# Order of Pool's work in the expert-gate loop, and per-bank credits for the PSUM banks of the expert down projection

A Trainium2 kernel in raw Bass, reviewed for correctness before it was run.

## The reference

~~~python
import math
import jax, jax.numpy as jnp
from jax import lax
import numpy as np
D_MODEL = 2048
BATCH = 1
SEQ = 512
DEPTH = 1
CHUNK = 64
EPS = 1e-6
SSM_WIDTH = D_MODEL // 4
SSM_GROUP = 16
SSM_GROUPS = SSM_WIDTH // SSM_GROUP
SSM_STATE = 64
MLSTM_WIDTH = D_MODEL - SSM_WIDTH
MLSTM_HEADS = 4
MLSTM_HEAD_DIM = MLSTM_WIDTH // MLSTM_HEADS
CONV_WIDTH = 4
PEER_HEADS = 8
PEER_QUERY_DIM = 256
PEER_NKEYS = 128
PEER_TOPK = 16
PEER_EXPERTS = PEER_NKEYS * PEER_NKEYS
PEER_TOKEN_BLOCK = 128
IN_SPLITS = (SSM_WIDTH, MLSTM_WIDTH, MLSTM_WIDTH, MLSTM_HEADS, MLSTM_HEADS, D_MODEL, D_MODEL)
IN_WIDTH = sum(IN_SPLITS)
IN_OFFSETS = tuple(int(o) for o in np.cumsum(IN_SPLITS)[:-1])
kernel_name = 'hybrid_s5_mlstm_peer_block'
def rmsnorm(x, g):
    xf = x.astype(jnp.float32)
    y = xf * lax.rsqrt(jnp.mean(xf * xf, axis=-1, keepdims=True) + EPS)
    return (y * g.astype(jnp.float32)).astype(x.dtype)
def s5_branch(u, lam_re, lam_im, log_dt, b_re, b_im, c_re, c_im, d_skip, w_glu):
    bsz, seq, _ = u.shape
    f32 = jnp.float32
    uf = u.astype(f32).reshape(bsz, seq, SSM_GROUPS, SSM_GROUP)
    lam = lax.complex(lam_re.astype(f32), lam_im.astype(f32))
    dt = jnp.exp(log_dt.astype(f32))[:, None]
    a_bar = jnp.exp(lam * dt)
    b_bar = ((a_bar - 1.0) / lam)[..., None] * lax.complex(b_re.astype(f32), b_im.astype(f32))
    bu = jnp.einsum('gph,bsgh->bsgp', b_bar, uf.astype(jnp.complex64))
    a_full = jnp.broadcast_to(a_bar, bu.shape)
    def combine(left, right):
        a_l, b_l = left
        a_r, b_r = right
        return a_r * a_l, a_r * b_l + b_r
    _, states = lax.associative_scan(combine, (a_full, bu), axis=1)
    c = lax.complex(c_re.astype(f32), c_im.astype(f32))
    y = jnp.real(jnp.einsum('ghp,bsgp->bsgh', c, states)) + d_skip.astype(f32).reshape(SSM_GROUPS, SSM_GROUP) * uf
    y = jax.nn.gelu(y.reshape(bsz, seq, SSM_WIDTH)).astype(u.dtype)
    val, gate = jnp.split(y @ w_glu, 2, axis=-1)
    return val * jax.nn.sigmoid(gate)
def causal_conv(x, w, b):
    seq = x.shape[1]
    xp = jnp.pad(x, ((0, 0), (CONV_WIDTH - 1, 0), (0, 0)))
    out = b
    for j in range(CONV_WIDTH):
        out = out + xp[:, j:j + seq] * w[j]
    return out
def _to_chunks(t):
    b, s = t.shape[:2]
    t = t.reshape((b, s // CHUNK, CHUNK) + t.shape[2:])
    t = jnp.swapaxes(t, 2, 3)
    return jnp.moveaxis(t, 1, 0)
def mlstm_chunkwise(q, k, v, i_pre, logf):
    bsz, seq, nh, dk = q.shape
    dv = v.shape[-1]
    f32 = jnp.float32
    causal = jnp.tril(jnp.ones((CHUNK, CHUNK), dtype=bool))
    def step(carry, inp):
        c_prev, n_prev, m_prev = carry
        qc, kc, vc, ic, fc = inp
        bcum = jnp.cumsum(fc, axis=-1)
        log_w = bcum[..., :, None] - bcum[..., None, :] + ic[..., None, :]
        log_w = jnp.where(causal, log_w, -jnp.inf)
        log_inter = bcum + m_prev[..., None]
        m_t = jnp.maximum(log_inter, jnp.max(log_w, axis=-1))
        w = jnp.exp(log_w - m_t[..., None])
        inter = jnp.exp(log_inter - m_t)
        sw = jnp.einsum('bhtd,bhsd->bhts', qc, kc) * w
        num = jnp.einsum('bhts,bhse->bhte', sw, vc) + inter[..., None] * jnp.einsum('bhed,bhtd->bhte', c_prev, qc)
        den = jnp.sum(sw, axis=-1) + inter * jnp.einsum('bhd,bhtd->bht', n_prev, qc)
        h = num / jnp.maximum(jnp.abs(den), jnp.exp(-m_t))[..., None]
        b_last = bcum[..., -1]
        m_new = m_t[..., -1]
        w_end = jnp.exp(b_last[..., None] - bcum + ic - m_new[..., None])
        decay = jnp.exp(b_last + m_prev - m_new)
        c_new = decay[..., None, None] * c_prev + jnp.einsum('bhs,bhse,bhsd->bhed', w_end, vc, kc)
        n_new = decay[..., None] * n_prev + jnp.einsum('bhs,bhsd->bhd', w_end, kc)
        return (c_new, n_new, m_new), h
    init = (jnp.zeros((bsz, nh, dv, dk), f32), jnp.zeros((bsz, nh, dk), f32), jnp.zeros((bsz, nh), f32))
    xs = (_to_chunks(q), _to_chunks(k), _to_chunks(v), _to_chunks(i_pre), _to_chunks(logf))
    _, hs = lax.scan(step, init, xs)
    hs = jnp.swapaxes(jnp.moveaxis(hs, 0, 1), 2, 3)
    return hs.reshape(bsz, seq, nh, dv)
def mlstm_branch(xm, z, i_raw, f_raw, conv_w, conv_b, w_q, w_k, w_v, b_i, b_f, mh_gain, skip, w_proj):
    bsz, seq, _ = xm.shape
    f32 = jnp.float32
    heads = lambda t: t.reshape(bsz, seq, MLSTM_HEADS, MLSTM_HEAD_DIM)
    xc = jax.nn.silu(causal_conv(xm, conv_w, conv_b))
    q = jnp.einsum('bshd,hde->bshe', heads(xc), w_q).astype(f32)
    k = (jnp.einsum('bshd,hde->bshe', heads(xc), w_k) * MLSTM_HEAD_DIM ** -0.5).astype(f32)
    v = jnp.einsum('bshd,hde->bshe', heads(xm), w_v).astype(f32)
    i_pre = (i_raw + b_i).astype(f32)
    logf = jax.nn.log_sigmoid((f_raw + b_f).astype(f32))
    h = mlstm_chunkwise(q, k, v, i_pre, logf)
    h = jax.nn.sigmoid(heads(z).astype(f32)) * h
    mu = jnp.mean(h, axis=-1, keepdims=True)
    var = jnp.mean(jnp.square(h - mu), axis=-1, keepdims=True)
    h = ((h - mu) * lax.rsqrt(var + EPS)).reshape(bsz, seq, MLSTM_WIDTH)
    h = h * mh_gain.astype(f32) + skip.astype(f32) * xc.astype(f32)
    return h.astype(xm.dtype) @ w_proj
def peer(h, w_query, key1, key2, expert_u, expert_v):
    bsz, seq, d = h.shape
    n_tok = bsz * seq
    hk = PEER_HEADS * PEER_TOPK
    t = h.reshape(n_tok, d)
    qr = (t @ w_query).reshape(n_tok, PEER_HEADS, PEER_QUERY_DIM)
    q1, q2 = jnp.split(qr, 2, axis=-1)
    s1 = jnp.einsum('thd,hnd->thn', q1, key1).astype(jnp.float32)
    s2 = jnp.einsum('thd,hnd->thn', q2, key2).astype(jnp.float32)
    v1, i1 = lax.top_k(s1, PEER_TOPK)
    v2, i2 = lax.top_k(s2, PEER_TOPK)
    cand = (v1[..., :, None] + v2[..., None, :]).reshape(n_tok, PEER_HEADS, PEER_TOPK * PEER_TOPK)
    cand_idx = (i1[..., :, None] * PEER_NKEYS + i2[..., None, :]).reshape(n_tok, PEER_HEADS, PEER_TOPK * PEER_TOPK)
    top_s, pos = lax.top_k(cand, PEER_TOPK)
    experts = jnp.take_along_axis(cand_idx, pos, axis=-1)
    gates = jax.nn.softmax(top_s, axis=-1).astype(h.dtype)
    def block(args):
        tb, eb, gb = args
        u = jnp.take(expert_u, eb, axis=0)
        act = jax.nn.gelu(jnp.einsum('ted,td->te', u, tb)) * gb
        vv = jnp.take(expert_v, eb, axis=0)
        return jnp.einsum('te,ted->td', act, vv)
    nb = n_tok // PEER_TOKEN_BLOCK
    out = lax.map(block, (t.reshape(nb, PEER_TOKEN_BLOCK, d),
                          experts.reshape(nb, PEER_TOKEN_BLOCK, hk),
                          gates.reshape(nb, PEER_TOKEN_BLOCK, hk)))
    return out.reshape(bsz, seq, d)
def setup_inputs(seed: int = 0) -> dict:
    key = jax.random.key(seed)
    keys = jax.random.split(key, 40)
    cnt = [0]
    f32 = jnp.float32
    def nk():
        cnt[0] += 1
        return keys[cnt[0] - 1]
    def nrm(shape, scale):
        return jax.random.normal(nk(), shape, f32) * scale
    L = DEPTH
    G, P, H = SSM_GROUPS, SSM_STATE, SSM_GROUP
    hd = MLSTM_HEAD_DIM
    half = PEER_QUERY_DIM // 2
    return {
        'x': nrm((BATCH, SEQ, D_MODEL), 1.0),
        'norm1_g': 1.0 + nrm((L, D_MODEL), 0.02),
        'w_in': nrm((L, D_MODEL, IN_WIDTH), D_MODEL ** -0.5),
        'lam_re': -0.5 + nrm((L, G, P), 0.01),
        'lam_im': jnp.pi * jnp.arange(P, dtype=f32) + nrm((L, G, P), 0.01),
        'log_dt': jax.random.uniform(nk(), (L, G), f32, math.log(1e-3), math.log(1e-1)),
        'b_re': nrm((L, G, P, H), (2 * H) ** -0.5),
        'b_im': nrm((L, G, P, H), (2 * H) ** -0.5),
        'c_re': nrm((L, G, H, P), (2 * P) ** -0.5),
        'c_im': nrm((L, G, H, P), (2 * P) ** -0.5),
        'd_skip': nrm((L, SSM_WIDTH), 1.0),
        'w_glu': nrm((L, SSM_WIDTH, 2 * D_MODEL), SSM_WIDTH ** -0.5),
        'conv_w': nrm((L, CONV_WIDTH, MLSTM_WIDTH), 0.5),
        'conv_b': nrm((L, MLSTM_WIDTH), 0.02),
        'w_q': nrm((L, MLSTM_HEADS, hd, hd), hd ** -0.5),
        'w_k': nrm((L, MLSTM_HEADS, hd, hd), hd ** -0.5),
        'w_v': nrm((L, MLSTM_HEADS, hd, hd), hd ** -0.5),
        'b_i': nrm((L, MLSTM_HEADS), 0.1),
        'b_f': jnp.linspace(3.0, 6.0, MLSTM_HEADS, dtype=f32) + nrm((L, MLSTM_HEADS), 0.1),
        'mh_gain': 1.0 + nrm((L, MLSTM_WIDTH), 0.02),
        'mlstm_skip': 1.0 + nrm((L, MLSTM_WIDTH), 0.02),
        'w_mlstm_out': nrm((L, MLSTM_WIDTH, D_MODEL), MLSTM_WIDTH ** -0.5),
        'w_out': nrm((L, D_MODEL, D_MODEL), D_MODEL ** -0.5),
        'norm2_g': 1.0 + nrm((L, D_MODEL), 0.02),
        'w_query': nrm((L, D_MODEL, PEER_HEADS * PEER_QUERY_DIM), D_MODEL ** -0.5),
        'key1': nrm((L, PEER_HEADS, PEER_NKEYS, half), half ** -0.5),
        'key2': nrm((L, PEER_HEADS, PEER_NKEYS, half), half ** -0.5),
        'expert_u': nrm((L, PEER_EXPERTS, D_MODEL), D_MODEL ** -0.5),
        'expert_v': nrm((L, PEER_EXPERTS, D_MODEL), (PEER_HEADS * PEER_TOPK) ** -0.5),
        'norm_f_g': 1.0 + nrm((D_MODEL,), 0.02),
    }
def reference(x, norm1_g, w_in, lam_re, lam_im, log_dt, b_re, b_im, c_re, c_im, d_skip, w_glu,
              conv_w, conv_b, w_q, w_k, w_v, b_i, b_f, mh_gain, mlstm_skip, w_mlstm_out, w_out,
              norm2_g, w_query, key1, key2, expert_u, expert_v, norm_f_g):
    h = x
    for l in range(DEPTH):
        hn = rmsnorm(h, norm1_g[l])
        proj = hn @ w_in[l]
        u_ssm, xm, z, i_raw, f_raw, g_a, g_b = jnp.split(proj, IN_OFFSETS, axis=-1)
        y_a = s5_branch(u_ssm, lam_re[l], lam_im[l], log_dt[l], b_re[l], b_im[l],
                        c_re[l], c_im[l], d_skip[l], w_glu[l])
        y_b = mlstm_branch(xm, z, i_raw, f_raw, conv_w[l], conv_b[l], w_q[l], w_k[l], w_v[l],
                           b_i[l], b_f[l], mh_gain[l], mlstm_skip[l], w_mlstm_out[l])
        merged = jax.nn.sigmoid(g_a) * y_a + jax.nn.sigmoid(g_b) * y_b
        h = h + merged @ w_out[l]
        h = h + peer(rmsnorm(h, norm2_g[l]), w_query[l], key1[l], key2[l], expert_u[l], expert_v[l])
    return rmsnorm(h, norm_f_g)
_drawn_inputs = setup_inputs
def setup_inputs(seed=0):
    import zlib
    import numpy as np
    out = dict(_drawn_inputs(seed))
    spreads = {}
    factors = {'lam_re': 64.0,
     'lam_im': 40.656,
     'log_dt': 42.48,
     'b_re': 55.344,
     'b_im': 56.032,
     'c_re': 55.68,
     'c_im': 56.568,
     'conv_b': 3.374,
     'b_i': 200.0,
     'mh_gain': 17.695,
     'mlstm_skip': 31.009,
     'norm2_g': 26.517,
     'norm_f_g': 23.239}
    for name, (base, spread) in spreads.items():
        noise = np.random.default_rng([zlib.crc32(name.encode()), seed]).standard_normal(out[name].shape)
        drawn = base * np.exp(spread * noise) if base else spread * noise
        out[name] = __import__('jax').numpy.asarray(drawn.astype(out[name].dtype))
    for name, factor in factors.items():
        out[name] = (out[name] * factor).astype(out[name].dtype)
    return out
~~~

## The kernel before

This version passed the check below.

Parts that the change does not touch are left out, as marked.

~~~python
from contextlib import ExitStack
import numpy as np
import concourse.bass as bass
from concourse import mybir
ALU = mybir.AluOpType
ACT = mybir.ActivationFunctionType
AX_X = mybir.AxisListType.X
F32 = mybir.dt.float32
F32R = mybir.dt.float32r
I32 = mybir.dt.int32
U32 = mybir.dt.uint32
P = 128
T = 512
D = 2048
KC = D // P
SSM_W, ML_W, HEADS, HD = 512, 1536, 4, 384
SC, MC, HC = SSM_W // P, ML_W // P, HD // P
TB = T // P
STATE, GROUP, GROUPS = 64, 16, 32
PH, NKEY, TOPK = 8, 128, 16
EPS = 1e-6
UNIT = 2048
U_SSM, U_XM, U_Z, U_GA, U_GB = 0, 4, 16, 28, 44
U_GLU, U_QKV, U_YB, U_WO = 60, 68, 76, 92
U_HEAD = 108
U_FILL = U_HEAD + 6 * PH
U_GATE = U_FILL + 4
U_LAST = U_GATE + 32
U_DOWN = U_LAST + 4
GROUPS_E = 32
N_FILL, N_GATE, N_LAST = 4 * PH, 4 * PH + 4, 4 * PH + 36
EARLY = (N_LAST + 4) // 4
U_PAIR = U_DOWN + 4 * (EARLY - 1)
N_STREAM = U_PAIR + 8 * (GROUPS_E - EARLY) + 4
O_GLU, O_QKV, O_YB, O_WO, O_UP = 60, 92, 132, 148, 164
V_G1, V_G2, V_GF, V_DSKIP, V_CW, V_CB, V_GAIN, V_SKIP = 0, 16, 32, 48, 52, 100, 112, 124
V_LRE, V_LIM, V_LDT, V_BI, V_BF, N_VEC = 136, 152, 168, 184, 185, 186
LOG2E, LN2_HI, LN2_LO = 1.4426950408889634, 0.693359375, -2.12194440e-4
ROUND = 12582912.0
HALF_PI = (1.5703125, 4.837512969970703125e-4, 7.54978995489188216e-8)
NEG_BIG = -3.0e38
S5_STEPS, ML_STEPS, PK_STEPS, PICK_STEPS = 164, 27, 67, 64
def build(nc, a, out_d):
    ctx = ExitStack()
    with ctx:
# ... lines 46 to 51 left out
        def sem(name):
            return ctx.enter_context(nc.semaphore(name))
# ... lines 54 to 160 left out
        def bank(name):
            return ctx.enter_context(nc.psum_tensor(name, [P, T], F32))
# ... lines 163 to 169 left out
        spill = nc.dram_tensor("spill", (56, P, T), F32).ap()
        ya_d = nc.dram_tensor("ya_d", (KC, P, T), F32).ap()
        gates_d = nc.dram_tensor("gates_d", (3, HEADS, T), F32).ap()
        h2_d = nc.dram_tensor("h2_d", (P, KC, T), F32).ap()
        up_d = nc.dram_tensor("up_d", (4 * EARLY, P, T), F32).ap()
        g_d = nc.dram_tensor("g_d", (16, P, P, 32), F32).ap()
# ... lines 176 to 214 left out
        gated_done, acthi_done, actlo_done = sem("gated_done"), sem("acthi_done"), sem("actlo_done")
        v_done, v_free = sem("v_done"), sem("v_free")
        fin_done, fin_out = sem("fin_done"), [sem("fin_out0"), sem("fin_out1")]
        dve_step, pool_step = sem("dve_step"), sem("pool_step")
# ... lines 219 to 234 left out
        def _(pool):
# ... lines 236 to 323 left out
                for c in range(HC):
                    pool.wait_ge(pv_free, 3 * h + c + 1)
                    pool.tensor_tensor(hh[:, c, :], hh[:, c, :], sz[:, c, :], ALU.mult).then_inc(hz_done, 1)
                pool.wait_ge(xclo_done, 3 * h + 3)
                for c in range(HC):
                    if c >= 2:
                        pool.wait_ge(hf_done, 3 * h + c - 1)
                    pool.tensor_tensor(xcf[:, c % 2, :], xc_hi[:, 3 * h + c, :].bitcast(F32),
                                       xc_lo[:, 3 * h + c, :].bitcast(F32), ALU.add).then_inc(xs_done, 1)
            pool.wait_ge(hf_done, 12)
            for b in range(2):
                pool.dma_start(yal[:, b, :], ya_d[b]).then_inc(yl_in[b], 16)
                pool.dma_start(sbl[:, b, :], spill[U_GB - U_XM + b]).then_inc(yl_in[b], 16)
            with pool.Fori(1, KC // 2) as p:
                for b in range(2):
                    pool.wait_ge(mt_done, 2 * p + b - 1)
                    pool.dma_start(yal[:, b, :], ya_d[2 * p + b]).then_inc(yl_in[b], 16)
                    pool.dma_start(sbl[:, b, :], spill[U_GB - U_XM + 2 * p + b]).then_inc(yl_in[b], 16)
            for b in range(2):
                pool.dma_start(xres[:, b, :], a["xT"][:, b, :]).then_inc(xr_in[b], 16)
            with pool.Fori(1, KC // 2) as p:
                for b in range(2):
                    pool.wait_ge(proj_free, O_WO + 2 * p + b - 1)
                    pool.dma_start(xres[:, b, :], a["xT"][:, 2 * p + b, :]).then_inc(xr_in[b], 16)
            pool.dma_start(key_raw[:], a["keys"]).then_inc(key_in, 16)
            pool.wait_ge(proj_free, O_UP)
            pool.dma_start(h2_d, h2[:]).then_inc(h2_out, 16)
            def next_lo(m, k):
                nm, nk = (m, 1) if k == 0 else (m + 1, 0)
                pool.wait_ge(hi_done, 2 * nm + nk + 1)
                pool.tensor_tensor(wlo[:, nk, :], raw[:, nk, :], whi[:, nk, :].bitcast(F32), ALU.subtract)\
                    .then_inc(lo_done, 1)
            def indices(hd):
                for r in range(2):
                    pool.wait_ge(eq_done, 2 * hd + r + 1)
                    for tb in range(TB):
                        e = eqs[r][:, tb * TOPK:(tb + 1) * TOPK, :]
                        last = pool.tensor_tensor(
                            e, e, i12[:, r, tb, :].unsqueeze(1).to_broadcast([P, TOPK, TOPK]), ALU.mult)
                    last.then_inc(eqm_done, 1)
            def head_lo(hd, units):
                for n in units:
                    next_lo(U_HEAD // 2 + 3 * hd + n // 2, n % 2)
            head_lo(0, range(6))
            with pool.Fori(1, PH) as hd:
                head_lo(hd, (0, 1))
                indices(hd - 1)
                head_lo(hd, (2, 3, 4, 5))
            next_lo(U_FILL // 2, 0)
            indices(PH - 1)
            for jj in (1, 2, 3):
                next_lo((U_FILL + jj) // 2, jj % 2)
            pool.wait_ge(glo_done, 1)
            lo_cols = gate_lo[:].rearrange("p (n w) -> p n w", w=8)
            def hot_low(n, b):
                pool.wait_ge(hotj_done, n + 1)
                pool.tensor_tensor(hot_jl[:, b, :, :], hot_j[:, b, :, :],
                                   lo_cols[:, n, :].unsqueeze(2).to_broadcast([P, 8, P]), ALU.mult)\
                    .then_inc(hotl_done, 1)
            with pool.Fori(0, 16) as r:
                for s in range(2):
                    for q in range(2):
                        hot_low(4 * r + 2 * s + q, q)
                        if q == 0:
                            next_lo(U_GATE // 2 + r, s)
            pool.wait_ge(hot_used, 4 + 128)
            pool.dma_start(h2[:], h2_d).then_inc(h2_in, 16)
            for s in range(2):
                pool.wait_ge(gst_out[s], 16 * 8)
            gg_src = g_d.rearrange("n i (g j) t -> g i n (j t)", j=4)
            for k in range(2):
                pool.wait_ge(up_out[k], 16)
                pool.dma_start(gl[:, k, :], up_d[k]).then_inc(up_in[k], 16)
            pool.dma_start(gg[:, 0, :, :], gg_src[0]).then_inc(g_in, 16)
            pool.wait_ge(g_in, 16)
            pool.dma_start(gg[:, 1, :, :], gg_src[1]).then_inc(g_in, 16)
            for k in range(2):
                pool.wait_ge(actlo_done, k + 1)
                pool.dma_start(gl[:, k, :], up_d[2 + k]).then_inc(up_in[k], 16)
            for k in range(2):
                pool.wait_ge(up_out[k], 16 * 2 * EARLY)
            with pool.Fori(1, EARLY) as g:
                for jj in range(4):
                    pool.wait_ge(actlo_done, 4 * g + jj - 1)
                    pool.dma_start(gl[:, jj % 2, :], up_d[4 * g + jj]).then_inc(up_in[jj % 2], 16)
                    if jj == 1:
                        pool.wait_ge(g_in, 16 * g + 16)
                        pool.wait_ge(gated_done, 4 * g)
                        pool.dma_start(gg[:, (g + 1) % 2, :, :], gg_src[g + 1]).then_inc(g_in, 16)
            with pool.Fori(EARLY, GROUPS_E - 1) as g:
                pool.wait_ge(g_in, 16 * g + 16)
                pool.wait_ge(gated_done, 4 * g)
                pool.dma_start(gg[:, (g + 1) % 2, :, :], gg_src[g + 1]).then_inc(g_in, 16)
            with pool.Fori(0, KC // 2) as p:
                for b in range(2):
                    pool.wait_ge(fin_done, 2 * p + b + 1)
                    pool.dma_start(out_d[:, 2 * p + b, :], fin[:, b, :]).then_inc(fin_out[b], 16)
            for b in range(2):
                pool.wait_ge(fin_out[b], 16 * 8)
        @block.scalar
        def _(act):
            def met():
                act.wait_ge(const_done, 4)
            def split_hi(m, k, free=None):
                act.wait_ge(raw_in[k], 16 * m + 16)
                if free is not None:
                    act.wait_ge(*free)
                act.activation(whi[:, k, :], raw[:, k, :], ACT.Copy).then_inc(hi_done, 1)
            def next_hi(m, k, free):
                nm, nk = (m, 1) if k == 0 else (m + 1, 0)
                split_hi(nm, nk, free)
            def squares(r, src):
                for d in range(KC):
                    if 16 * r + d >= 2:
                        act.wait_ge(ssq_done, 16 * r + d - 1)
                    if r == 0 and d % 4 == 0:
                        act.wait_ge(x_in[d // 4], 16)
                    act.activation(sq[:, d % 2, :], src[:, d, :], ACT.Square).then_inc(sq_done, 1)
                act.wait_ge(ms_done, r + 1)
                act.activation(rs[:], ms[:], ACT.Sqrt).then_inc(rt_done, 1)
            act.wait_ge(const_done, 4)
            act.activation(ones_r[:], ones[:], ACT.Copy).then_inc(onesr_done, 1)
            squares(0, x)
            split_hi(0, 0)
            with act.Fori(0, KC) as d:
                met()
                act.wait_ge(xn_done, d + 1)
                act.activation(hn_hi[:, d, :], x[:, d, :], ACT.Copy).then_inc(ahi_done, 1)
# ... lines 452 to 583 left out
                ups(hd)
            for jj in range(4):
                next_hi((U_FILL + jj) // 2, jj % 2, (proj_done, O_UP + N_FILL + jj))
                stored_up((N_FILL + jj) // 2, jj % 2)
                if jj == 1:
                    softmax_exp(PH - 1)
                if jj == 2:
                    for v in range(3):
                        act.wait_ge(tr_done, v + 1)
                        act.activation(gate_hi[:] if v == 0 else slot_t[:, v - 1, :], (dn, pv[0], pv[1])[v][:],
                                       ACT.Copy).then_inc(trc_done, 1)
            act.wait_ge(trc_done, 3)
            act.sem_inc(gps_free, 4)
            with act.Fori(0, 8) as r2:
                for s2 in range(2):
                    block_no = 2 * r2 + s2
                    m = U_GATE // 2 + block_no
                    act.wait_ge(gst_out[s2], 16 * r2)
                    for s in range(2):
                        next_hi(m, s, (proj_done, O_UP + N_GATE + 2 * block_no + s))
                        for b in range(4 * s, 4 * s + 4):
                            act.wait_ge(hot_used, 4 + 8 * block_no + b + 1)
                            act.activation(gst[:, s2, :, 4 * b:4 * b + 4],
                                           vo[b % 4][:].rearrange("p (t j) -> p j t", t=4), ACT.Copy)\
                                .then_inc(gps_free, 1)
                        stored_up(N_GATE // 2 + block_no, s)
                    act.wait_ge(gps_free, 4 + 8 * block_no + 8)
                    act.dma_start(g_d[block_no], gst[:, s2, :, :]).then_inc(gst_out[s2], 16)
            def act_high(g, par, jj):
                act.activation(act_hi[:, par, jj, :], gl[:, jj % 2, :], ACT.Copy).then_inc(acthi_done, 1)
            for jj in range(4):
                next_hi((U_LAST + jj) // 2, jj % 2, (proj_done, O_UP + N_LAST + jj))
                stored_up((N_LAST + jj) // 2, jj % 2)
                if jj == 2:
                    for j0 in range(4):
                        act.wait_ge(gated_done, j0 + 1)
                        act_high(0, 0, j0)
            with act.Fori(0, EARLY - 1) as g:
                for jj in range(4):
                    m, k = U_DOWN // 2 + 2 * g + jj // 2, jj % 2
                    act.wait_ge(proj_done, O_UP + 4 * EARLY)
                    next_hi(m, k, (v_done, 16 * g + 4 * jj))
                    met()
                    if jj == 0:
                        act.wait_ge(v_done, 16 * g)
                    act.wait_ge(gated_done, 4 * g + jj + 5)
                    act_high(g + 1, (g + 1) % 2, jj)
            with act.Fori(EARLY - 1, GROUPS_E - 1) as g:
                for jj in range(4):
                    m = U_PAIR // 2 + 4 * (g - (EARLY - 1)) + jj
                    split_hi(m, 1, (v_done, 16 * g + 4 * jj))
                    act.wait_ge(proj_done, O_UP + 4 * g + jj + 5)
                    act.wait_ge(actlo_done, 4 * g + jj + 3)
                    act.activation(gl[:, jj % 2, :], mm[jj % 2][:], ACT.Gelu_apprx_tanh).then_inc(proj_free, 1)
                    split_hi(m + 1, 0, (proj_done, O_UP + 4 * g + jj + 5))
                    met()
                    if jj == 0:
                        act.wait_ge(v_done, 16 * g)
                    act.wait_ge(gated_done, 4 * g + jj + 5)
                    act_high(g + 1, (g + 1) % 2, jj)
            for jj in range(3):
                nu = N_STREAM - 4 + jj + 1
                split_hi(nu // 2, nu % 2, (v_done, 16 * (GROUPS_E - 1) + 4 * jj))
            act.wait_ge(v_free, 16 * GROUPS_E)
            squares(2, h2)
        @block.vector
        def _(dve):
            n = [0]
            def step(ins):
                n[0] += 1
                ins.then_inc(dve_step, 1)
                dve.wait_ge(dve_step, n[0])
            def stepper(s, at):
                k = [0]
                def one(ins, wait=True, apart=False):
                    k[0] += 1
                    ins.then_inc(s, 1)
                    if wait:
                        dve.wait_ge(s, at + k[0])
                    if apart:
                        carrier()
                return one, k
            def carrier():
                dve.sem_inc(waited, 1)
            def split_lo(m, k):
                dve.wait_ge(hi_done, 2 * m + k + 1)
                dve.tensor_tensor(wlo[:, k, :], raw[:, k, :], whi[:, k, :].bitcast(F32), ALU.subtract)\
                    .then_inc(lo_done, 1)
            def next_lo(m, k):
                nm, nk = (m, 1) if k == 0 else (m + 1, 0)
                split_lo(nm, nk)
            def newton(one, y, ms_, tmp):
                one(dve.tensor_tensor(tmp, y, y, ALU.mult))
                one(dve.tensor_tensor(tmp, tmp, ms_, ALU.mult))
                one(dve.tensor_scalar(tmp, tmp, -0.5, 1.5, ALU.mult, ALU.add))
                one(dve.tensor_tensor(y, y, tmp, ALU.mult))
            def norm_scale(r):
                dve.wait_ge(ssq_done, KC * (r + 1))
                dve.tensor_scalar(ms[:], st[:], 1.0 / D, EPS, ALU.mult, ALU.add).then_inc(ms_done, 1)
                dve.wait_ge(rt_done, r + 1)
                step(dve.reciprocal(rs[:], rs[:]))
                dve.wait_ge(ms_done, r + 1)
                newton(step, rs[:], ms[:], nt[:])
            def cols(v0, nv):
                return vec[:, v0:v0 + nv].rearrange("p (d o) -> p d o", o=1)
            dve.wait_ge(vec_in, 16)
            norm_scale(0)
            def xn(d):
                dve.scalar_tensor_tensor(x[:, d, :], x[:, d, :], cols(V_G1, KC)[:, d, :], rs[:],
                                         ALU.mult, ALU.mult).then_inc(xn_done, 1)
            def xlo(d):
                dve.wait_ge(ahi_done, d + 1)
                dve.tensor_tensor(hn_lo[:, d, :], x[:, d, :], hn_hi[:, d, :].bitcast(F32), ALU.subtract)\
                    .then_inc(alo_done, 1)
            split_lo(0, 0)
            xn(0)
            with dve.Fori(1, KC) as d:
                xn(d)
                xlo(d - 1)
            xlo(KC - 1)
            for nu in range(SC):
                next_lo(nu // 2, nu % 2)
            C = {}
            def col(name):
                if name not in C:
                    C[name] = len(C)
                return cw[:, C[name], :]
# ... lines 711 to 804 left out
            with dve.Fori(U_XM // 2, U_Z // 2) as m:
                for k in range(2):
                    next_lo(m, k)
            gi, g1, g2, gf = (gt[0:HEADS, i, :] for i in range(4))
            go, gm, g5 = (gout[0:HEADS, i, :] for i in range(3))
# ... lines 810 to 812 left out
            with dve.Fori(U_Z // 2, U_GA // 2 - 1) as m:
                for k in range(2):
                    next_lo(m, k)
            dve.wait_ge(ge_sem, 2)
            ts(g1, g2, 2.0, None, ALU.add)
# ... lines 818 to 832 left out
            for k in range(2):
                next_lo(U_GA // 2 - 1, k)
            with dve.Fori(0, SC) as c:
                one, count = stepper(s5_step, S5_STEPS * c)
                dve.wait_ge(chunk_done, c + 1)
                for k in range(4):
                    m = U_GA // 2 + 4 * c + k
                    next_lo(m, 0)
                    dve.wait_ge(out_i_done, 4 * c + k - 1 if k else 4 * c)
                    tc_, ts_ = tab[:, k % 2, 0, :], tab[:, k % 2, 1, :]
# ... lines 843 to 867 left out
                    dve.tensor_tensor_scan(wst[:, 1, :], rb, rin[:, 1, :], 0.0, ALU.mult, ALU.add).then_inc(scan_done, 1)
                    next_lo(m, 1)
                    dve.wait_ge(scan_done, 8 * c + 2 * k + 2)
                    one(dve.tensor_tensor(dtmp[:, 0, :], wst[:, 0, :], tc_, ALU.mult), wait=False)
# ... lines 872 to 881 left out
            with dve.Fori(0, 4) as q:
                for k in range(2):
                    next_lo(U_GLU // 2 + q, k)
                    for b in range(2):
                        f = 4 * q + 2 * k + b
# ... lines 887 to 976 left out
            with dve.Fori(0, KC // 2) as p:
                for k in range(2):
                    next_lo(U_YB // 2 + p, k)
                    dve.wait_ge(yl_in[k], 32 * p + 32)
                    dve.wait_ge(proj_done, O_YB + 2 * p + k + 1)
# ... lines 982 to 987 left out
            with dve.Fori(0, KC // 2) as p:
                for k in range(2):
                    next_lo(U_WO // 2 + p, k)
                    dve.wait_ge(xr_in[k], 16 * p + 16)
                    dve.wait_ge(proj_done, O_WO + 2 * p + k + 1)
# ... lines 993 to 1071 left out
            g_cols = gate_hi[:].bitcast(F32).rearrange("p (n w) -> p n w", w=8)
            iota_b = iota[:].unsqueeze(1).to_broadcast([P, 8, P])
            dve.wait_ge(h2_out, 16)
            with dve.Fori(0, 32) as r:
                for b in range(2):
                    n8 = 2 * r + b
                    dve.wait_ge(hot_used, 2 * n8 + 2)
                    dve.tensor_tensor(hot_j[:, b, :, :], iota_b, j_cols[:, n8, :].unsqueeze(2).to_broadcast([P, 8, P]),
                                      ALU.is_equal).then_inc(hotj_done, 1)
                    dve.tensor_tensor(hot_i[:, b, :, :], iota_b, i_cols[:, n8, :].unsqueeze(2).to_broadcast([P, 8, P]),
                                      ALU.is_equal)
                    dve.wait_ge(hotj_done, n8 + 1)
                    dve.tensor_tensor(hot_jh[:, b, :, :], hot_j[:, b, :, :],
                                      g_cols[:, n8, :].unsqueeze(2).to_broadcast([P, 8, P]), ALU.mult)\
                        .then_inc(hoth_done, 1)
            def gate(par, jj, num):
                g3 = gl[:, jj % 2, :].rearrange("p (n t) -> p n t", n=16)
                dve.tensor_tensor(g3, g3, gg[:, par, :, :].rearrange("p n (j t) -> p n j t", j=4)[:, :, jj, :],
                                  ALU.mult).then_inc(gated_done, 1)
            def act_low(par, jj, num):
                dve.wait_ge(acthi_done, num + 1)
                dve.tensor_tensor(act_lo[:, par, jj, :], gl[:, jj % 2, :], act_hi[:, par, jj, :].bitcast(F32),
                                  ALU.subtract).then_inc(actlo_done, 1)
            def add_down(g, jj):
                for b in range(4):
                    dve.wait_ge(v_done, 16 * g + 4 * jj + b + 1)
                    dve.tensor_tensor(h2[:, 4 * jj + b, :], h2[:, 4 * jj + b, :], vo[b][:], ALU.add)\
                        .then_inc(v_free, 1)
            for jj in range(4):
                next_lo((U_LAST + jj) // 2, jj % 2)
                if jj == 2:
                    dve.wait_ge(g_in, 16)
                    for j0 in range(4):
                        dve.wait_ge(up_in[j0 % 2], 16 * (j0 // 2) + 16)
                        gate(0, j0, j0)
                        act_low(0, j0, j0)
            dve.wait_ge(h2_in, 16)
            for k in range(2):
                dve.wait_ge(up_out[k], 16 * 2 * EARLY)
            with dve.Fori(0, EARLY - 1) as g:
                dve.wait_ge(g_in, 16 * g + 32)
                for jj in range(4):
                    m, k = U_DOWN // 2 + 2 * g + jj // 2, jj % 2
                    next_lo(m, k)
                    dve.wait_ge(up_in[k], 16 * (2 * g + jj // 2) + 48)
                    gate((g + 1) % 2, jj, 4 * g + 4 + jj)
                    act_low((g + 1) % 2, jj, 4 * g + 4 + jj)
                    add_down(g, jj)
            with dve.Fori(EARLY - 1, GROUPS_E - 1) as g:
                dve.wait_ge(g_in, 16 * g + 32)
                for jj in range(4):
                    m = U_PAIR // 2 + 4 * (g - (EARLY - 1)) + jj
                    split_lo(m, 1)
                    dve.wait_ge(proj_free, O_UP + 4 * g + jj + 5)
                    gate((g + 1) % 2, jj, 4 * g + 4 + jj)
                    split_lo(m + 1, 0)
                    act_low((g + 1) % 2, jj, 4 * g + 4 + jj)
                    add_down(g, jj)
            for jj in range(4):
                nu = N_STREAM - 4 + jj + 1
                if jj < 3:
                    split_lo(nu // 2, nu % 2)
                add_down(GROUPS_E - 1, jj)
            dve.wait_ge(v_free, 16 * GROUPS_E)
            norm_scale(2)
            with dve.Fori(0, KC // 2) as p:
                for b in range(2):
                    dve.wait_ge(fin_out[b], 16 * p)
                    dve.scalar_tensor_tensor(fin[:, b, :], h2[:, 2 * p + b, :], cols(V_GF, KC)[:, 2 * p + b, :],
                                             rs[:], ALU.mult, ALU.mult).then_inc(fin_done, 1)
        @block.tensor
        def _(pe):
            def mm3(out, lh, ll, rh, rl, start, stop):
                pe.matmul(out, lh, rh, start=start, stop=False)
                pe.matmul(out, lh, rl, start=False, stop=False)
                return pe.matmul(out, ll, rh, start=False, stop=stop)
            def w(k, c0, width=P):
                return whi[:, k, c0:c0 + width], wlo[:, k, c0:c0 + width]
            def proj(m, k, o, rh, rl, kc=KC, b=None, c0=0, wait=True):
                if wait:
                    pe.wait_ge(lo_done, 2 * m + k + 1)
                pe.wait_ge(proj_free, o - 1)
                out = mm[k if b is None else b][:]
                for d in range(kc):
                    last = mm3(out, *w(k, c0 + P * d), rh[:, d, :], rl[:, d, :], d == 0, d == kc - 1)
                last.then_inc(proj_done, 1)
            def sum_squares(r):
                for d in range(KC):
                    pe.wait_ge(sq_done, KC * r + d + 1)
                    pe.matmul(st[:], ones[:], sq[:, d % 2, :], start=(d == 0), stop=(d == KC - 1))\
                        .then_inc(ssq_done, 1)
            pe.wait_ge(const_done, 4)
            sum_squares(0)
            pe.wait_ge(lo_done, 1)
            for d in range(KC):
                pe.wait_ge(alo_done, d + 1)
                last = mm3(mm[0][:], *w(0, P * d), hn_hi[:, d, :], hn_lo[:, d, :], d == 0, d == KC - 1)
            last.then_inc(proj_done, 1)
            pe.wait_ge(lo_done, 2)
            for d in range(KC):
                last = mm3(mm[1][:], *w(1, P * d), hn_hi[:, d, :], hn_lo[:, d, :], d == 0, d == KC - 1)
            last.then_inc(proj_done, 1)
            for nu in (2, 3):
                proj(nu // 2, nu % 2, nu, hn_hi, hn_lo)
            pe.wait_ge(wif_in, 16)
            for d in range(KC):
                last = pe.matmul(pv[0][0:64, :], wif[:, d, :], x[:, d, :], start=(d == 0), stop=(d == KC - 1))
            last.then_inc(if_done, 1)
            with pe.Fori(U_XM // 2, U_GA // 2) as m:
                for k in range(2):
                    proj(m, k, 2 * m + k, hn_hi, hn_lo)
            def s5_out(c, k):
                pe.wait_ge(out_r_done, 4 * c + k + 1)
                pe.matmul(dn[32 * k:32 * k + 32, :], cc[:, 0, k, :], rout[:, 0, :], start=True, stop=False)
                pe.wait_ge(out_i_done, 4 * c + k + 1)
                pe.matmul(dn[32 * k:32 * k + 32, :], cc[:, 1, k, :], rout[:, 1, :], start=False, stop=True)\
                    .then_inc(cm_done, 1)
            with pe.Fori(0, SC) as c:
                for k in range(4):
                    m = U_GA // 2 + 4 * c + k
                    proj(m, 0, 2 * m, hn_hi, hn_lo)
                    if k:
                        s5_out(c, k - 1)
                    else:
                        pe.wait_ge(chunk_done, c + 1)
                        pe.wait_ge(bc_in, 16 * c + 16)
                        pe.wait_ge(ylo_done, c)
# ... lines 1199 to 1280 left out
            pe.wait_ge(mglo_done, KC)
            with pe.Fori(0, KC // 2) as p:
                for k in range(2):
                    proj(U_WO // 2 + p, k, O_WO + 2 * p + k, mg_hi, mg_lo)
            sum_squares(1)
            pe.wait_ge(alo_done, 2 * KC)
            pe.wait_ge(klo_done, 1)
            with pe.Fori(0, PH) as hd:
                m = U_HEAD // 2 + 3 * hd
                for k in range(2):
                    pe.wait_ge(lo_done, 2 * m + k + 1)
                    pe.wait_ge(qlo_done, 2 * hd)
                    for d in range(KC):
                        last = mm3(pv[k][:], *w(k, P * d), t_hi[:, d, :], t_lo[:, d, :], d == 0, d == KC - 1)
                    last.then_inc(qp_done, 1)
                proj(m + 1, 0, O_UP + 4 * hd, t_hi, t_lo)
                for k in range(2):
                    pe.wait_ge(qlo_done, 2 * hd + k + 1)
                    pe.wait_ge(sco_free, 2 * hd)
                    for tb in range(TB):
                        ts_ = slice(P * tb, P * tb + P)
                        last = mm3(sb_[k][:, ts_], qq_hi[:, k, ts_], qq_lo[:, k, ts_],
                                   key_hi[:, hd, k, :], key_lo[:, hd, k, :], True, True)
                    last.then_inc(sco_done, 1)
                for jj in (1, 2, 3):
                    proj(m + 1 + jj // 2, jj % 2, O_UP + 4 * hd + jj, t_hi, t_lo)
            for jj in range(4):
                if jj == 3:
                    pe.wait_ge(slot_done, 2 * PH)
                    pe.wait_ge(qlo_done, 2 * PH)
                    for v in range(3):
                        for tb in range(TB):
                            last = pe.transpose((dn, pv[0], pv[1])[v][:, P * tb:P * tb + P],
                                                slot[:, v, tb, :, :].rearrange("p h k -> p (h k)"), ident[:])
                        last.then_inc(tr_done, 1)
                proj((U_FILL + jj) // 2, jj % 2, O_UP + N_FILL + jj, t_hi, t_lo)
            pe.sem_inc(hot_used, 4)
            with pe.Fori(0, 16) as r:
                for s in range(2):
                    m, n = U_GATE // 2 + r, 2 * r + s
                    pe.wait_ge(lo_done, 2 * m + s + 1)
                    pe.wait_ge(proj_free, O_UP + N_GATE + n - 1)
                    for q in range(2):
                        for d in range(8 * q, 8 * q + 8):
                            last = mm3(mm[s][:], *w(s, P * d), t_hi[:, d, :], t_lo[:, d, :], d == 0, d == KC - 1)
                        if q == 1:
                            last.then_inc(proj_done, 1)
                        pe.wait_ge(hoth_done, 2 * n + q + 1)
                        pe.wait_ge(hotl_done, 2 * n + q + 1)
                        for v in range(8):
                            b = 2 * q + v // 4
                            if v % 4 == 0:
                                pe.wait_ge(gps_free, 4 * n + b + 1)
                            o = vo[b % 4][:, P * (v % 4):P * (v % 4) + P]
                            pe.matmul(o, hot_i[:, q, v, :], hot_jh[:, q, v, :], start=True, stop=False)
                            last = pe.matmul(o, hot_i[:, q, v, :], hot_jl[:, q, v, :], start=False, stop=True)
                            if v % 4 == 3:
                                last.then_inc(hot_used, 1)
            for jj in range(4):
                proj((U_LAST + jj) // 2, jj % 2, O_UP + N_LAST + jj, t_hi, t_lo)
            def down(k, g, par, m, v0):
                pe.wait_ge(lo_done, 2 * m + k + 1)
                pe.wait_ge(actlo_done, 4 * g + 4)
                pe.wait_ge(v_free, v0)
                for b in range(4):
                    for jj in range(4):
                        last = mm3(vo[b][:], *w(k, 512 * jj + P * b), act_hi[:, par, jj, :],
                                   act_lo[:, par, jj, :], jj == 0, jj == 3)
                    last.then_inc(v_done, 1)
            pe.wait_ge(gps_free, 4 + 128)
            with pe.Fori(0, EARLY - 1) as g:
                for jj in range(4):
                    down(jj % 2, g, g % 2, U_DOWN // 2 + 2 * g + jj // 2, 16 * g + 4 * jj)
            with pe.Fori(EARLY - 1, GROUPS_E - 1) as g:
                for jj in range(4):
                    m = U_PAIR // 2 + 4 * (g - (EARLY - 1)) + jj
                    proj(m, 0, O_UP + 4 * (g + 1) + jj, t_hi, t_lo, b=jj % 2)
                    down(1, g, g % 2, m, 16 * g + 4 * jj)
            for jj in range(4):
                nu = N_STREAM - 4 + jj
                down(nu % 2, GROUPS_E - 1, (GROUPS_E - 1) % 2, nu // 2, 16 * (GROUPS_E - 1) + 4 * jj)
            sum_squares(2)
def _blocks(w):
    din, f = w.shape
    return w.reshape(din // P, P, f // P, P).transpose(2, 1, 0, 3).reshape(f // P, P, din)
def _stream(i):
    s = np.zeros((N_STREAM, P, UNIT), np.float32)
    w_in = i["w_in"][0]
    z1 = SSM_W + 2 * ML_W
    ga = z1 + 2 * HEADS
    s[U_SSM:U_GA] = _blocks(w_in[:, 0:z1])
    s[U_GA:U_GLU] = _blocks(w_in[:, ga:])
    g = i["w_glu"][0].reshape(SC, P, 2, 8, 2, P).transpose(3, 1, 4, 2, 0, 5)
    s[U_GLU:U_QKV] = g.reshape(8, P, UNIT)
    for h in range(HEADS):
        q, k, v = (i[n][0, h].reshape(HC, P, HD).transpose(1, 0, 2) for n in ("w_q", "w_k", "w_v"))
        a, b = s[U_QKV + 2 * h], s[U_QKV + 2 * h + 1]
        a[:, 0:3 * HD], a[:, 3 * HD:4 * HD] = q.reshape(P, -1), v[:, 0]
        b[:, 0:3 * HD], b[:, 3 * HD:5 * HD] = k.reshape(P, -1), v[:, 1:3].reshape(P, -1)
    s[U_YB:U_WO, :, 0:ML_W] = _blocks(i["w_mlstm_out"][0])
    s[U_WO:U_HEAD] = _blocks(i["w_out"][0])
    up = i["expert_u"][0].reshape(P, P, KC, P).transpose(1, 3, 2, 0).reshape(P, P, UNIT)
    down = i["expert_v"][0].reshape(P, GROUPS_E, 4, 4, 512).transpose(1, 3, 0, 2, 4).reshape(4 * GROUPS_E, P, UNIT)
    heads = s[U_HEAD:U_FILL].reshape(PH, 6, P, UNIT)
    heads[:, 0:2] = _blocks(i["w_query"][0]).reshape(PH, 2, P, UNIT)
    heads[:, 2:6] = up[0:N_FILL].reshape(PH, 4, P, UNIT)
    s[U_FILL:U_DOWN] = up[N_FILL:4 * EARLY]
    s[U_DOWN:U_PAIR] = down[0:4 * (EARLY - 1)]
    s[U_PAIR:N_STREAM - 4:2] = up[4 * EARLY:]
    s[U_PAIR + 1:N_STREAM - 4:2] = down[4 * (EARLY - 1):-4]
    s[N_STREAM - 4:] = down[-4:]
    return s
def _vectors(i):
    v = np.zeros((P, N_VEC), np.float32)
    def put(at, x):
        x = x.reshape(-1, P).T
        v[:, at:at + x.shape[1]] = x
    put(V_G1, i["norm1_g"][0])
    put(V_G2, i["norm2_g"][0])
    put(V_GF, i["norm_f_g"])
    put(V_DSKIP, i["d_skip"][0])
    put(V_CW, i["conv_w"][0])
    put(V_CB, i["conv_b"][0])
    put(V_GAIN, i["mh_gain"][0])
    put(V_SKIP, i["mlstm_skip"][0])
    put(V_LRE, i["lam_re"][0])
    put(V_LIM, i["lam_im"][0])
    put(V_LDT, np.repeat(i["log_dt"][0], STATE))
    v[0:HEADS, V_BI] = i["b_i"][0]
    v[32:32 + HEADS, V_BF] = i["b_f"][0]
    return v
def _s5_tables(i):
    b_tab = np.zeros((SC + 1, P, 2, P), np.float32)
    c_tab = np.zeros((P, 2, 16, 32), np.float32)
# ... lines 1415 to 1421 left out
def kernel(**inputs):
# ... lines 1423 to 1438 left out
    args = {n: nc.dram_tensor(n, v.shape, F32, kind="ExternalInput").ap() for n, v in arrays.items()}
    out = nc.dram_tensor("out", (P, KC, T), F32, kind="ExternalOutput").ap()
# ... lines 1441 to 1445 left out
~~~

## The change

In the gate loop, Pool now produces both low halves of a unit's gate one-hots before it splits the low part of the next weight unit, so that the tensor engine gets its one-hot operands sooner. In the down projection, `v_free` starts with four credits and `down` waits for each `vo` bank on its own. The tensor engine can then refill bank 0 while the vector engine still adds banks 1 to 3 into `h2`. The two final waits on `v_free` are raised by the same four.

~~~diff
--- before.py
+++ after.py
@@ -383,10 +383,9 @@
             with pool.Fori(0, 16) as r:
                 for s in range(2):
                     for q in range(2):
                         hot_low(4 * r + 2 * s + q, q)
-                        if q == 0:
-                            next_lo(U_GATE // 2 + r, s)
+                    next_lo(U_GATE // 2 + r, s)
             pool.wait_ge(hot_used, 4 + 128)
             pool.dma_start(h2[:], h2_d).then_inc(h2_in, 16)
             for s in range(2):
                 pool.wait_ge(gst_out[s], 16 * 8)
@@ -643,9 +642,9 @@
                     act_high(g + 1, (g + 1) % 2, jj)
             for jj in range(3):
                 nu = N_STREAM - 4 + jj + 1
                 split_hi(nu // 2, nu % 2, (v_done, 16 * (GROUPS_E - 1) + 4 * jj))
-            act.wait_ge(v_free, 16 * GROUPS_E)
+            act.wait_ge(v_free, 4 + 16 * GROUPS_E)
             squares(2, h2)
         @block.vector
         def _(dve):
             n = [0]
@@ -1131,9 +1130,9 @@
                 nu = N_STREAM - 4 + jj + 1
                 if jj < 3:
                     split_lo(nu // 2, nu % 2)
                 add_down(GROUPS_E - 1, jj)
-            dve.wait_ge(v_free, 16 * GROUPS_E)
+            dve.wait_ge(v_free, 4 + 16 * GROUPS_E)
             norm_scale(2)
             with dve.Fori(0, KC // 2) as p:
                 for b in range(2):
                     dve.wait_ge(fin_out[b], 16 * p)
@@ -1340,15 +1339,16 @@
                 proj((U_LAST + jj) // 2, jj % 2, O_UP + N_LAST + jj, t_hi, t_lo)
             def down(k, g, par, m, v0):
                 pe.wait_ge(lo_done, 2 * m + k + 1)
                 pe.wait_ge(actlo_done, 4 * g + 4)
-                pe.wait_ge(v_free, v0)
                 for b in range(4):
+                    pe.wait_ge(v_free, v0 + b + 1)
                     for jj in range(4):
                         last = mm3(vo[b][:], *w(k, 512 * jj + P * b), act_hi[:, par, jj, :],
                                    act_lo[:, par, jj, :], jj == 0, jj == 3)
                     last.then_inc(v_done, 1)
             pe.wait_ge(gps_free, 4 + 128)
+            pe.sem_inc(v_free, 4)
             with pe.Fori(0, EARLY - 1) as g:
                 for jj in range(4):
                     down(jj % 2, g, g % 2, U_DOWN // 2 + 2 * g + jj // 2, 16 * g + 4 * jj)
             with pe.Fori(EARLY - 1, GROUPS_E - 1) as g:
~~~

## The check

The check is the build for the chip, then a run in the instruction-level simulator with its race detector on. The run must end, and the outputs must be finite and agree with the reference within bounds. The ways it can end:

A. it passes
B. a data race: two accesses to the same memory (SBUF, PSUM or DRAM) that nothing orders, a PSUM bank conflict among them
C. a semaphore race: a wait that different increments can meet, or an increment or clear that is not ordered with a wait and can change what the wait sees
D. deadlock or hang: instructions wait on each other for ever, whether the build finds the cycle, the simulator stops, or the run times out
E. NaN or inf turns up in an output or on the way
F. wrong values: finite, but they differ from the reference by more than the check allows
G. a read of memory that was never written or still holds another tile's data, or an access out of bounds
H. the build refuses the kernel: no space, an operand or instruction that the hardware rules do not allow, or a check of the builder such as low-precision accumulation
I. the chip stops the program with an error

## The review, before the run

**`v_free` counts.** PE adds 4 after `pe.wait_ge(gps_free, 4 + 128)`, so ACT's evacuation of the gate results has finished before any bank is granted. For unit u = 4g+jj, bank b waits for `v0 + b + 1` = 4u+b+1. With the 4 credits, that means 4u+b-3 adds are done, and the last of these is unit u-1's add of the same bank. Unit 0 passes on the credits alone. The total is 4 + 16*32 = 516, which matches both final waits.

**Two producers on `v_free`.** PE increments it once and DVE increments it afterwards. DVE's first add needs `v_done` ≥ 1, which PE reaches only after its own `sem_inc` and wait, so the two are ordered.

**`vo` banks.** Each is [128, 512] fp32, one whole bank. PE writing bank 0 while DVE reads bank 1 is legal.

**Other buffers in the down phase.** `act_hi`, `whi` and `wlo` reuse is gated by `v_done`, `proj_done`, `hi_done` and `actlo_done`. None of these relied on the old wait for all four banks.

**Gate loop, deadlock.** `hot_low(2n+1)` needs `hotj_done` ≥ 2n+2. DVE gives that once `hot_used` ≥ 4n+4, that is, once PE has finished unit n-1. It does not need the low part of unit n+1, so the new order makes no cycle.

**Gate loop, buffers.** `hot_jl[:, q]` is still protected through DVE's `hot_used` wait. `wlo` for unit n+1 is still protected because ACT's `next_hi` waits `proj_done` for unit n-1.

**`lo_done`, the place deserving least trust.** Pool and DVE both increment this one counter, and PE reads it as a position in the stream. The counter means what PE assumes only if the increments come in stream order. Inside the gate loop Pool alone increments it. At the end Pool hands over to DVE:

- Pool's last call is r=15, s=1: `next_lo(95, 1)` splits unit 192 (`U_LAST`) into `wlo[:, 0]`, waits `hi_done` ≥ 193 and raises `lo_done` from 192 to 193.
- DVE's first call after its hot loop is `next_lo(96, 0)`. It splits unit 193 into `wlo[:, 1]`, waits `hi_done` ≥ 194 and also increments `lo_done`.
- PE's `proj` of unit 192 waits `lo_done` ≥ 193.

What orders Pool's increment before DVE's? DVE needs ACT's `hi_done` of unit 193. ACT reaches that after its last bank wait, `hot_used` ≥ 4 + 120 + 8 = 132, and after `proj_done` ≥ `O_UP + N_LAST`.

PE's last `hot_used` increment needs `hotl_done` ≥ 64, which is Pool's `hot_low(63)`. In the old code the split of unit 192 sat at `q == 0`, before `hot_low(63)` in Pool's program. The chain Pool split, `hotl_done`, `hot_used`, `hi_done`, DVE split therefore held.

In the new code `hot_low(63)` comes first and the split of unit 192 follows it. `hotl_done` = 64 no longer says anything about that split.

The other paths do not close the gap. `proj_done` ≥ 232 covers only the gate units, up to unit 191. DVE's last hot wait is `hot_used` ≥ 128. DVE's `g_in` and `h2_in` waits come after its first split here. The raw load of unit 193 reuses the slot of unit 191, so as a two-slot stream it should need only `lo_done` ≥ 192; that loader is not shown.

Pool's and DVE's increments of `lo_done` are therefore unordered. If DVE's lands first, PE's wait for 193 passes while Pool is still writing `wlo[:, 0]`. A raw reload waiting for 193 could likewise overwrite `raw[:, 0]` under Pool's read. Pool will probably win in simulated time, so the values may well come out right, but a wait that two different increments can meet is what a race detector reports. A data race on `wlo` or `raw` is the second reading of the same fault.

**Earlier handover, for comparison.** From the `w_out` phase to Pool's `head_lo`, `pool.wait_ge(proj_free, O_UP)` covers DVE's last split, so that one is ordered.

**Numerics and shapes.** No operand, start or stop flag, or layout changes.

A 0.10, B 0.08, C 0.76, D 0.02, E 0.01, F 0.01, G 0.01, H 0.005, I 0.005

Forecast: C

## The result

The version failed with a semaphore race.

~~~text
SemaphoreRace: DVE (I-4678) increments semaphore 103:lo_done from 193 to 194 and is not ordered after SP (I-8946)'s wait for it >= 193, which can be met by Pool (I-773) (incremented it to 193) and also by this update: on hardware the wait may pass after either.
~~~

## The repair

A later version passed the same check. Against the failing version:

~~~diff
--- before.py
+++ after.py
@@ -1090,18 +1090,19 @@
             def act_low(par, jj, num):
                 dve.wait_ge(acthi_done, num + 1)
                 dve.tensor_tensor(act_lo[:, par, jj, :], gl[:, jj % 2, :], act_hi[:, par, jj, :].bitcast(F32),
                                   ALU.subtract).then_inc(actlo_done, 1)
             def add_down(g, jj):
                 for b in range(4):
                     dve.wait_ge(v_done, 16 * g + 4 * jj + b + 1)
                     dve.tensor_tensor(h2[:, 4 * jj + b, :], h2[:, 4 * jj + b, :], vo[b][:], ALU.add)\
                         .then_inc(v_free, 1)
+            dve.wait_ge(lo_done, U_LAST + 1)
             for jj in range(4):
                 next_lo((U_LAST + jj) // 2, jj % 2)
                 if jj == 2:
                     dve.wait_ge(g_in, 16)
                     for j0 in range(4):
                         dve.wait_ge(up_in[j0 % 2], 16 * (j0 // 2) + 16)
                         gate(0, j0, j0)
                         act_low(0, j0, j0)
             dve.wait_ge(h2_in, 16)
~~~

## Why

**The fault.** Pool and DVE both increment `lo_done`, one step per weight unit. Waiters read its value as a position in the stream, so the two engines' increments must come in stream order. The change removed what ordered them at the place where Pool hands over to DVE.

**The numbers.** `U_GATE` is 160 and `U_LAST` is 192. Pool's last `next_lo(U_GATE // 2 + r, s)`, at r = 15 and s = 1, is `next_lo(95, 1)`. It splits unit 192 and takes `lo_done` from 192 to 193. DVE's first call after its hot loop is `next_lo(96, 0)`. It splits unit 193 and is meant to take the counter from 193 to 194. These are the two increments the tool names.

**What ordered them before.** DVE's split waits `hi_done` ≥ 194.

- ACT makes that increment in the first `next_hi` after its gate loop, and so after its last `hot_used` wait, 4 + 8*15 + 7 + 1 = 132.
- PE raises `hot_used` to 132 only after `pe.wait_ge(hotl_done, 2 * n + q + 1)` with n = 31 and q = 1, that is 64.
- Pool raises `hotl_done` to 64 with `hot_low(63)`.

With the `if q == 0:` form, the split of unit 192 stood before `hot_low(63)` in Pool's program. The chain from Pool's `lo_done` increment to DVE's was therefore complete.

**What the change did.** The split now follows the `q` loop and therefore `hot_low(63)`. `hotl_done` = 64 then says nothing about it. `proj_done` ≥ `O_UP + N_LAST` = 232 covers gate units only up to unit 191. DVE's last `hot_used` wait is 2*63 + 2 = 128, and its `g_in` and `h2_in` waits come later. Nothing else shown places DVE's increment after Pool's.

**The message.** An SP wait for 193 can be met by Pool's increment and, in another order, by DVE's. In the simulated run Pool was first, since DVE's update is reported as 193 to 194. The checker objects to the order that is not enforced. SP's code is left out. With two `raw` slots, a wait at 193 fits the reload of `raw[:, 0]` after unit 192, but that is inferred. PE's `proj` of unit 192 waits for the same value and is exposed in the same way.

**The repair.** `dve.wait_ge(lo_done, U_LAST + 1)` holds DVE at 193 before its first split of the tail. At that point every `lo_done` increment up to 193 is made without DVE's next one, and the last of them is Pool's. DVE's update can then only be 193 to 194, after Pool has finished. A wait for 193 that passes now proves that unit 192 is split.

This cures the fault rather than silencing the check, because it restores the missing edge. It makes no cycle: Pool's split of unit 192 needs `hi_done` ≥ 193, which ACT raises inside its gate loop without any of DVE's tail work.

**What the repair keeps.** The repair adds only that line. Pool's new order, which opened the gap, and all the `v_free` edits, which had no part in it, stay in the version that passed: `pe.sem_inc(v_free, 4)`, the per-bank waits in `down`, and the final waits for 4 + 16*32 = 516.

**Not settled.** Whether wrong values would ever appear in practice is not run. Nor is moving the split back under `q == 0` while keeping the `v_free` part.

## On a chip

Yes, if DVE's split finished before Pool's: SP and PE could then pass their waits for 193 early, so PE could read a `wlo[:, 0]` that is not yet written, or a reload could overwrite `raw[:, 0]` under Pool, giving wrong values. This rests on the code, with SP's use of its wait inferred, and on the Trainium skill's "Trainium Architecture — The Big Picture", which states that engines run in parallel and synchronise only through semaphores. How often DVE would win on a chip is not shown.

## The review in hindsight

The forecast was right, and so was its cause. The deciding step was to ask "What orders Pool's increment before DVE's?" and to follow DVE's `hi_done` wait back through ACT's 132, PE's `hotl_done` 64 and Pool's `hot_low(63)`. The review then noted that the split had moved from before `hot_low(63)` to after it.

It put PE's wait for 193 first and the raw reload second. The tool named an SP wait for 193, which fits that second reading, although SP's code is left out. The review closed the `v_free` part as safe, and the later passing version keeps that part unchanged.

## What to carry to other kernels

When two engines increment one counting semaphore in turn, find for each handover the chain that puts the first engine's last increment before the second engine's first one. An instruction moved past another semaphore increment on its engine can cut such a chain even when every count still adds up and there is no deadlock. Where a handover follows a loop, check the loop's last trip. In the passing version a wait by the incoming engine on the counter itself, at the handover value, restored the order; before using such a wait, check that the counter can reach that value only through increments that come before the handover, and that the wait closes no cycle.
